# A change to a kernel

A Trainium2 kernel in raw Bass. Each change is traced through the code before it is run; then its result is given, and at the end why.

## The inputs

From the reference program:

~~~python
D_MODEL = 1024
BATCH = 1
SEQ = 1024
DEPTH = 2
DEC_BATCH = 8
DEC_SEQ = 1
PAST_LEN = 8192
PAGE_SIZE = 128
D_MIX = D_MODEL
S5_WIDTH = D_MIX // 4
S5_GROUP = 16
S5_GROUPS = S5_WIDTH // S5_GROUP
S5_STATE = 64
S5_DT_MIN = 1e-3
S5_DT_MAX = 1e-1
MLA_HEADS = 8
MLA_NOPE = 64
MLA_ROPE = 32
MLA_V = 64
MLA_WIDTH = MLA_HEADS * MLA_V
MLA_Q_LORA = D_MODEL // 4
MLA_KV_LORA = D_MODEL // 8
MLA_SCALE = (MLA_NOPE + MLA_ROPE) ** -0.5
ROPE_THETA = 10000.0
GLA_HEADS = 4
GLA_WIDTH = D_MIX - S5_WIDTH - MLA_WIDTH
GLA_DV = GLA_WIDTH // GLA_HEADS
GLA_DK = GLA_DV // 2
GLA_GATE_RANK = 16
GLA_GATE_NORM = 16.0
GLA_CHUNK = 64
D_FF = 11 * D_MODEL // 4
CONV_W = 3
QBLOCK = 128
RMS_EPS = 1e-6
NEG_INF = -1e30
IN_SPLITS = (S5_WIDTH, MLA_Q_LORA, MLA_KV_LORA, MLA_ROPE, GLA_HEADS * GLA_DK, GLA_HEADS * GLA_DK, GLA_WIDTH, GLA_GATE_RANK, GLA_WIDTH)
D_IN = sum(IN_SPLITS)
kernel_name = 'hymba_style_s5_mla_gla_convglu_step'
~~~

The reference program's inputs, by name, type and shape:

~~~text
x_prompt: float32 [1, 1024, 1024]
x_sample: float32 [8, 1, 1024]
cache_mla_ckv: float32 [2, 640, 128, 128]
cache_mla_krope: float32 [2, 640, 128, 32]
page_table: int32 [8, 64]
state_s5: float32 [2, 8, 16, 64, 2]
state_gla: float32 [2, 8, 4, 32, 64]
state_ffn_conv: float32 [2, 8, 2, 2816]
norm_mix_g: float32 [2, 1024]
w_in: float32 [2, 1024, 1456]
s5_a_re: float32 [2, 16, 64]
s5_a_im: float32 [2, 16, 64]
s5_log_dt: float32 [2, 16]
s5_b_re: float32 [2, 16, 64, 16]
s5_b_im: float32 [2, 16, 64, 16]
s5_c_re: float32 [2, 16, 16, 64]
s5_c_im: float32 [2, 16, 16, 64]
s5_d: float32 [2, 256]
s5_w_glu: float32 [2, 256, 256]
s5_b_glu: float32 [2, 256]
mla_q_norm_g: float32 [2, 256]
mla_w_qb: float32 [2, 256, 768]
mla_kv_norm_g: float32 [2, 128]
mla_w_uk: float32 [2, 128, 8, 64]
mla_w_uv: float32 [2, 128, 8, 64]
gla_w_gate: float32 [2, 16, 128]
gla_b_gate: float32 [2, 128]
gla_norm_g: float32 [2, 256]
w_out: float32 [2, 1024, 1024]
norm_ffn_g: float32 [2, 1024]
w_ffn_in: float32 [2, 1024, 5632]
ffn_conv_w: float32 [2, 3, 2816]
ffn_conv_b: float32 [2, 2816]
w_ffn_out: float32 [2, 2816, 1024]
norm_final_g: float32 [1024]
~~~

## The kernel

This version passes the check below. Parts that the changes do not touch are left out, as marked.

~~~python
import math
import concourse.bass as bass
from concourse import mybir
F32 = mybir.dt.float32
F32R = mybir.dt.float32r
I32 = mybir.dt.int32
U32 = mybir.dt.uint32
ALU = mybir.AluOpType
ACT = mybir.ActivationFunctionType
AX = mybir.AxisListType.X
P = 128
D_MODEL = 1024
SEQ = 1024
DEPTH = 2
SAMPLES = 8
PAST_LEN = 8192
PAGE = 128
TOKENS = SEQ + SAMPLES
# ... lines 19 to 25 left out
HEADS, NOPE, ROPE, V_DIM, LATENT, Q_LORA = 8, 64, 32, 64, 128, 256
MLA_SCALE = (NOPE + ROPE) ** -0.5
GLA_HEADS, GLA_DK, GLA_DV, GLA_RANK, GLA_CHUNK = 4, 32, 64, 16, 64
GLA_NORM = 16.0
D_FF = 2816
FT = D_FF // P
EPS = 1e-6
NEG = -1e30
QT = SEQ // P
# ... lines 35 to 53 left out
    def __init__(self, eng, sem, base=0):
        self.eng, self.sem, self.base, self.n = eng, sem, base, 0
    def link(self, ins):
        self.n += 1
        ins.then_inc(self.sem, 1)
        self.eng.wait_ge(self.sem, self.base + self.n)
V_MIX, V_FFN, V_FIN, V_CW, V_CB, V_D, V_BGLU, V_QN, V_KVN, V_BG, V_GN = 0, 8, 16, 24, 90, 112, 114, 116, 118, 119, 120
def n3(t):
    return t.rearrange("p (n j) -> p n j", n=NSPLIT)
class Trunk:
    def __init__(self, nc, I, O, scratch):
        self.nc, self.I, self.O, self.scratch = nc, I, O, scratch
        self.sems = []
        sb = self.sb
        self.xT = sb("xT", [P, KT, TOKENS])
        base = (nc.sbuf_base + 31) // 32 * 32
        self.hc = sb("hc", [P, KT, TOKENS])
        self.big = sb("big", [P, FT * TOKENS])
        self.wring = sb("wring", [P, 3 * D_FF])
        at = lambda name, shape, word, dt=F32R: nc.alloc_sbuf_tensor_at(name, shape, dt, offset=base + 4 * word)
        two = lambda name, shape, words: [at(f"{name}{i}", shape, w) for i, w in enumerate(words)]
# ... lines 75 to 89 left out
        self.inW = [at(f"inW{i}", [P, 2 * n], big_at + w) for i, (w, n) in enumerate(zip(self.in_words, (D_MODEL, D_MODEL, D_MODEL, P)))]
        assert tail + 6 * D_MODEL <= KT * TOKENS + FT * TOKENS + 3 * D_FF
        self.cst = sb("cst", [P, CONST_COLS])
        self.rstd = sb("rstd", [P, TOKENS])
        self.s5par = sb("s5par", [P, 40, S5_GROUPS])
        self.vec = sb("vec", [P, 160])
        self.cbufT = sb("cbufT", [P, FT, 16])
        self.gtail = sb("gtail", [P, FT, 10])
# ... lines 98 to 103 stand in the diff
    def sem(self, name):
        s = self.nc.alloc_semaphore(name)
        self.sems.append(s)
        return s
    def end_stage(self):
        self.nc.clear_and_free_semaphores(self.sems)
        self.nc.all_engine_barrier()
        self.sems = []
    def C(self, name, w=None):
        a, n = CONST_AT[name]
        return self.cst[:, a:a + (w or n)]
    def T(self, i, n=1):
        return self.big[:, i * TOKENS:(i + n) * TOKENS]
    def W(self, a, n):
        return self.wring[:, a:a + n]
    def V(self, c, n=1):
        return self.vec[:, c:c + n]
    def psn(self, b):
        return self.ps[:, b:b + NSPLIT, 0:NCOL]
    def product(self, pe, bank, pairs, ready=None):
        last = None
        for k, (lhsT, rhs) in enumerate(pairs):
            if ready:
                ready(k)
            for n in range(NSPLIT):
                last = pe.matmul(self.ps[0:lhsT.shape[1], bank + n, 0:NCOL], lhsT, rhs[:, n * NCOL:(n + 1) * NCOL],
                                 start=(k == 0), stop=(k == len(pairs) - 1))
        return last
    def split_product(self, pe, bank, terms, ready=None):
        last = None
        for k, (wh, wl, xh, xl) in enumerate(terms):
            if ready:
                ready(k)
            for i, (w, x) in enumerate(((wh, xh), (wl, xh), (wh, xl))):
                for n in range(NSPLIT):
                    last = pe.matmul(self.ps[:, bank + n, 0:NCOL], w, x[:, n * NCOL:(n + 1) * NCOL],
# ... lines 140 to 145 left out
    def setup(self):
        nc, I, ps, xT, hc, big, vec, cst, idx_f = self.nc, self.I, self.ps, self.xT, self.hc, self.big, self.vec, self.cst, self.idx_f
        ident = self.C("ident", P)
# ... lines 149 to 161 left out
        with nc.Block() as block:
# ... lines 163 to 185 left out
            def _(act):
                act.wait_ge(z_tr, 1)
                act.activation(xT[:, :, SEQ:TOKENS], ps[:, 4, 0:64].rearrange("p (k b) -> p k b", b=8), ACT.Copy).then_inc(z_xs, 1)
                for k in range(KT):
                    act.wait_ge(z_tr, 2 * k + 2)
                    act.activation(xT[:, k, 0:512], ps[:, 2 * k % 4, :], ACT.Copy).then_inc(z_ev[0], 1)
                    if k < KT - 1:
# ... lines 193 to 197 left out
                        act.activation(self.rstd[:, :] if k == 0 else square[k % 2], xT[:, k, :], ACT.Square).then_inc(z_sq, 1)
            @block.vector
            def _(dve):
# ... lines 201 to 216 left out
                s.link(dve.tensor_tensor(picked, picked, self.C("page_of").unsqueeze(1).to_broadcast([P, pages // PAGES_GATHER, PAGES_GATHER]), ALU.mult))
                page = self.W(2 * pages, pages // PAGES_GATHER)
                s.link(dve.reduce_sum(page, picked, AX))
                page = page.rearrange("p (b g) -> p b g", b=SAMPLES)
                rope_row = idx_f[:, 0:LAPS, :]
                s.link(dve.tensor_scalar(rope_row.rearrange("p g b -> p b g"), page, float(ROWS_PAGE), self.C("row"), ALU.mult, ALU.add))
                for half in range(2):
                    dve.tensor_scalar(idx_f[:, LAPS + half:LAPS + GATHERS:2, :], rope_row, 2.0, float(half), ALU.mult, ALU.add).then_inc(z_dve, 1)
    def project(self):
# ... lines 226 to 231 stand in the diff
        a_sq = self.sem("a_sq")
        a_stat = self.sem("a_stat")
        a_var = self.sem("a_var")
        a_sd = self.sem("a_sd")
        a_h = self.sem("a_h")
        a_l = self.sem("a_l")
        a_prep = self.sem("a_prep")
# ... lines 239 to 245 left out
        tiles = [(9, [(C_CQ, P, 0)]), (10, [(C_CQ + P, P, 0)]), (11, [(C_CKV, P, 0)]),
# ... lines 247 to 249 left out
                 (8, [(C_GLOW, GLA_RANK, 0)])]
# ... lines 251 to 260 left out
        w_in = L("w_in").rearrange("(k p) n -> p k n", p=P)
        ones, ident = C("ones"), C("ident", P)
# ... lines 263 to 278 left out
        b256 = lambda a: a.unsqueeze(2).to_broadcast([P, S5_GROUPS, S5_CH])
        sg, nsg = C("sign"), C("nsign")
        with nc.Block() as block:
            @block.gpsimd
            def _(pool):
                rows = L("s5_a_re").rearrange("g p -> p g"), L("s5_a_im").rearrange("g p -> p g")
                par_in = {"LR": rows[0], "LI": rows[1]}
# ... lines 286 to 290 left out
                pool.dma_start(par("DT"), L("s5_log_dt").partition_broadcast(P)).then_inc(a_s5in, 16)
                b_re, b_im = (L(x).rearrange("g p c -> p g c") for x in ("s5_b_re", "s5_b_im"))
# ... lines 293 to 295 left out
                c_re, c_im = (L(x).rearrange("g c p -> (g c) p") for x in ("s5_c_re", "s5_c_im"))
# ... lines 297 to 300 left out
                for dst, name, k in ((V_FFN, "norm_ffn_g", KT), (V_D, "s5_d", 2), (V_BGLU, "s5_b_glu", 2),
                                     (V_QN, "mla_q_norm_g", 2), (V_KVN, "mla_kv_norm_g", 1), (V_BG, "gla_b_gate", 1),
                                     (V_GN, "gla_norm_g", 2), (V_CB, "ffn_conv_b", FT)):
                    pool.dma_start(V(dst, k), L(name).rearrange("(k p) -> p k", p=P)).then_inc(a_s5in, 16)
                for i in range(3):
                    pool.dma_start(V(V_CW + FT * i, FT), L("ffn_conv_w")[i].rearrange("(k p) -> p k", p=P)).then_inc(a_s5in, 16)
            S5_IN = 16 * (5 + 4 + 8 + 8 + 3)
# ... lines 308 to 313 stand in the diff
                        sp.wait_ge(a_mm, before[-1] + 1)
                    if home[m] == 2:
# ... lines 316 to 321 stand in the diff
                self.product(pe, 3, [(ones, rstd[:, :]), (ones, T(0))]).then_inc(a_stat, 1)
                for m, (dst, parts) in enumerate(tiles):
                    pe.wait_ge(a_wl, m + 1)
                    if m == 1:
                        pe.wait_ge(a_var, 1)
                    if m >= 2:
                        pe.wait_ge(a_ev, m - 1)
                    for k in range(KT):
                        if m == 0:
                            pe.wait_ge(a_l, k + 1)
                        wH, wL = slot(m, "H")[:, k, :], slot(m, "L")[:, k, :]
# ... lines 333 to 337 left out
                    if m == 4:
                        pe.wait_ge(a_s5in, S5_IN)
                        for o in range(2):
                            for j in range(2):
                                last = pe.transpose(ps[:, 6 + o, j * P:(j + 1) * P], craw[:, o, j, :], ident)
                        last.then_inc(a_ct, 1)
            @block.scalar
            def _(act):
# ... lines 346 to 348 left out
                act.activation(T(0), xT[:, KT - 1, :], ACT.Square).then_inc(a_sq, 1)
                act.wait_ge(a_vec, 16)
                def high(k):
                    act.activation(self.inH[:, k, :], xT[:, k, :], ACT.Copy, scale=V(V_MIX + k)).then_inc(a_h, 1)
# ... lines 353 to 359 left out
                act.activation(rstd[:, :], rstd[:, :], ACT.Sqrt).then_inc(a_sd, 1)
                def functions(n):
                    act.wait_ge(a_s5z, n)
                    if n == 1:
                        act.activation(par("dt"), par("DT"), ACT.Exp).then_inc(a_s5e, 1)
                    elif n == 2:
                        act.activation(par("er"), par("x"), ACT.Exp).then_inc(a_s5e, 1)
# ... lines 367 to 374 left out
            def _(dve):
                s = Steps(dve, a_dve)
                TT, TS, STT = dve.tensor_tensor, dve.tensor_scalar, dve.scalar_tensor_tensor
                def low_weights(m):
                    dve.wait_ge(a_wh, m + 1)
                    TT(slot(m, "L"), slot(m, "raw"), slot(m, "H"), ALU.subtract).then_inc(a_wl, 1)
                def low(k):
                    dve.wait_ge(a_h, k + 1)
                    STT(self.inL[:, k, :], xT[:, k, :], V(V_MIX + k), self.inH[:, k, :], ALU.mult, ALU.subtract).then_inc(a_l, 1)
                def drain(m):
                    dve.wait_ge(a_mm, m + 1)
                    TT(n3(T(tiles[m][0])[0:cols[m], :]), self.psn(3 * (m % 2))[0:cols[m]], n3(rstd[0:cols[m], :]), ALU.mult).then_inc(a_ev, 1)
# ... lines 387 to 481 left out
                TS(n3(rstd[:, :]), self.psn(3), 1.0 / D_MODEL, EPS, ALU.mult, ALU.add).then_inc(a_var, 1)
# ... lines 483 to 519 left out
    def s5(self):
        nc, ps, hc, big = self.nc, self.ps, self.hc, self.big
        L, T, V, C, W, par = self.of_layer, self.T, self.V, self.C, self.W, self.par
        ident, half_swap = C("ident", P), C("half_swap")
# ... lines 524 to 556 left out
        X = big[:, R1 + 4112:R1 + 4112 + 16 * XW].rearrange("p (g k) -> p g k", g=16)
# ... lines 558 to 582 left out
        with nc.Block() as block:
            @block.sync
            def _(sp):
                sp.dma_start(wglu, L("s5_w_glu").rearrange("(k p) c -> p k c", p=P)).then_inc(b_in, 16)
                sp.dma_start(hraw, L("state_s5").rearrange("b g p r -> (b g) (p r)")).then_inc(b_in, 16)
# ... lines 588 to 603 left out
                for m in range(2):
                    rows = sy[m * P:(m + 1) * P]
                    sp.dma_start(yT[:, m, 0:SEQ].rearrange("p (t k) -> p t k", t=S5_STEP), rows[:, :, SAMPLES:YW]).then_inc(b_yt, 16)
                    sp.dma_start(yT[:, m, SEQ:TOKENS], rows[:, 0, 0:SAMPLES]).then_inc(b_yt, 16)
                sp.wait_ge(b_hrow, 2)
                sp.dma_start(L("new_s5_sample").rearrange("b g p r -> (b g) (p r)"), hrow[:, 0, :]).then_inc(b_out, 16)
                sp.dma_start(L("new_s5_prompt").rearrange("b g p r -> (b g) (p r)"), hrow[0:16, 1, :]).then_inc(b_out, 16)
# ... lines 611 to 616 left out
            def _(pe):
# ... lines 618 to 626 left out
                for t in range(S5_STEP):
                    if t == 6:
                        pe.wait_ge(b_ke, 2)
                    bank = (5, 6, 7, 1)[t // 2]
# ... lines 631 to 676 left out
                pe.transpose(ps[0:16, 6, P:2 * P], h1[:, 0:16], ident).then_inc(b_ht, 1)
                pe.wait_ge(b_ge, 4)
                pe.wait_ge(b_ye, 6)
                for m in range(2):
                    self.product(pe, 3 * m, [(wglu[:, k, m * P:(m + 1) * P], yT[:, k, :]) for k in range(2)]).then_inc(b_g, 1)
            @block.scalar
            def _(act):
# ... lines 684 to 720 left out
                for m in range(2):
                    act.wait_ge(b_g, m + 1)
                    act.activation(n3(sgm[:, m * TOKENS:(m + 1) * TOKENS]), self.psn(3 * m), ACT.Sigmoid, bias=V(V_BGLU + m)).then_inc(b_sg, 1)
            @block.vector
            def _(dve):
                s = Steps(dve, b_dve)
                STT, TT = dve.scalar_tensor_tensor, dve.tensor_tensor
# ... lines 728 to 757 left out
                def back(q):
                    TT(ta, quarter(w, q), quarter(turn_c, q), ALU.mult)
                    dve.wait_ge(b_sf, q + 1)
                    s.link(TT(tb, ps[:, SWAP_W[q], :], quarter(turn_s, q), ALU.mult))
                    TT(H[:, 4 * q:4 * q + 4, SAMPLES + 1:HW], ta.rearrange("p (g k) -> p g k", g=4),
                       tb.rearrange("p (g k) -> p g k", g=4), ALU.add).then_inc(b_h, 1)
                    dve.wait_ge(b_h, q + 1)
                forward(0)
                forward(1)
                back(0)
                forward(2)
                back(1)
                forward(3)
                back(2)
                back(3)
                b8 = lambda x: x.unsqueeze(2).to_broadcast([P, 16, SAMPLES])
# ... lines 774 to 779 left out
                for m in range(2):
                    STT(yT[:, m, 0:SEQ].rearrange("p (t k) -> p t k", t=S5_STEP),
                        T(m)[:, 0:SEQ].rearrange("p (k t) -> p t k", t=S5_STEP), V(V_D + m),
                        yT[:, m, 0:SEQ].rearrange("p (t k) -> p t k", t=S5_STEP), ALU.mult, ALU.add).then_inc(b_du, 1)
                    STT(yT[:, m, SEQ:TOKENS], T(m)[:, SEQ:TOKENS], V(V_D + m), yT[:, m, SEQ:TOKENS], ALU.mult, ALU.add).then_inc(b_du, 1)
# ... lines 785 to 790 left out
    def gla(self):
        nc, ps, hc, big = self.nc, self.ps, self.hc, self.big
        L, T, V, C, W = self.of_layer, self.T, self.V, self.C, self.W
        ident, gmask, hblock = C("ident", P), C("gla_mask"), C("head_block")
        c_in = self.sem("c_in")
        c_z = self.sem("c_z")
        c_act = self.sem("c_act")
        c_dve = self.sem("c_dve")
        c_pre = self.sem("c_pre")
# ... lines 800 to 806 stand in the diff
        c_o = self.sem("c_o")
        c_var = self.sem("c_var")
        c_sd = self.sem("c_sd")
        c_on = self.sem("c_on")
        c_ot = self.sem("c_ot")
        c_fin = self.sem("c_fin")
        c_vs = self.sem("c_vs")
        c_vb = self.sem("c_vb")
# ... lines 815 to 821 stand in the diff
        RING = 6
        at = [0]
# ... lines 824 to 835 stand in the diff
        s0 = take(512).rearrange("p (b v) -> p b v", b=8)
        vb = take(512).rearrange("p (b v) -> p b v", b=8)
        snbd = take(2048).rearrange("p (b c) -> p b c", b=8)
        qs = take(64)
        SC = GLA_DK ** -0.5
        NB = QT
# ... lines 842 to 850 stand in the diff
                    sp.dma_start(vb[32 * h:32 * h + 32], self.scratch["gla_v"][:, 64 * h:64 * h + 64].partition_broadcast(32)).then_inc(c_vb, 16)
                sp.wait_ge(c_sn, 1)
                sp.dma_start(L("new_gla_sample").rearrange("b h d v -> (h d) b v"), s0).then_inc(c_out, 16)
                sp.wait_ge(c_st, 2 * NB + 1)
                for h in range(GLA_HEADS):
                    sp.dma_start(L("new_gla_prompt")[0, h], S[2 * NB % RING][32 * h:32 * h + 32, 64 * h:64 * h + 64]).then_inc(c_out, 16)
# ... lines 857 to 871 stand in the diff
                            t = 2 * q + j
                            last = pe.transpose(ps[:, 3 + q, j * 256 + m * P:j * 256 + (m + 1) * P], T(4 + m)[:, t * P:(t + 1) * P], ident)
                    last.then_inc(c_tr, 1)
# ... lines 875 to 906 stand in the diff
                    last.then_inc(c_o, 1)
                def third(n):
                    pe.wait_ge(c_on, n + 1)
                    if n >= 2:
                        pe.wait_ge(c_fin, n - 1)
                    w = P if n < NB else SAMPLES
                    for m in range(2):
                        last = pe.transpose(ps[:, 6 + n % 2, m * P:m * P + w], osb[n % 2][0:w, m * P:(m + 1) * P], ident[0:w, 0:w])
                    last.then_inc(c_ot, 1)
                first(0)
                for n in range(NB):
                    if n + 1 < NB:
                        first(n + 1)
                    second(n)
# ... lines 921 to 927 stand in the diff
                last.then_inc(c_o, 1)
                third(NB - 1)
                third(NB)
# ... lines 931 to 942 stand in the diff
                    act.activation(vt[:, 2 * q:2 * q + 2, :].rearrange("p t c -> p (t c)"), ps[:, 3 + q, :], ACT.Copy).then_inc(c_tre, 1)
                act.wait_ge(c_tr, 5)
                act.activation(vt[0:8, 8, :], ps[0:8, 7, 0:256], ACT.Copy).then_inc(c_tre, 1)
# ... lines 946 to 1007 stand in the diff
                        dve.wait_ge(c_o, n - 1)
                    TT(attm[n % 2], ps[:, n % 2, :].rearrange("p (h i) -> p h i", h=4), gmask.unsqueeze(1).to_broadcast([P, 4, P]),
# ... lines 1010 to 1034 stand in the diff
                                   ALU.mult, ALU.mult)
                    last.then_inc(c_fin, 1)
                front(0)
# ... lines 1038 to 1048 stand in the diff
        L, T, V, C, W = self.of_layer, self.T, self.V, self.C, self.W
        ident, ones, swap, causal = C("ident", P), C("ones"), C("rope_swap"), C("causal")
        d_tab = self.sem("d_tab")
        d_sq = self.sem("d_sq")
        d_ss = self.sem("d_ss")
        d_var = self.sem("d_var")
        d_sd = self.sem("d_sd")
        d_sw = self.sem("d_sw")
# ... lines 1057 to 1084 left out
        at = [1344]
        def take(n):
            at[0] += n
            return W(at[0] - n, n)
# ... lines 1089 to 1094 left out
        st = W(256, 16)
        self.qs = qs = W(1024, 64).rearrange("p (b h) -> p b h", b=8)
        self.qr = qr = W(1088, 64).rearrange("p (b h) -> p b h", b=8)
        self.ckv_s, self.kpe_s, self.ct_s = W(1184, 8), self.wring[0:ROPE, 1192:1200], self.wring[0:8, 1200:1328]
        vt = big[:, 5 * TOKENS:5 * TOKENS + QT * 512].rearrange("p (t c) -> p t c", t=QT)
# ... lines 1100 to 1137 left out
        with nc.Block() as block:
            @block.sync
            def _(sp):
# ... lines 1141 to 1156 left out
                sp.dma_start(wuv, L("mla_w_uv").rearrange("l h n -> l (h n)")).then_inc(e_wv, 16)
                weights(1)
                sp.wait_ge(d_tre, 5)
                sp.dma_start(L("new_ckv_prompt").rearrange("b g p c -> p (b g) c"), ct[:, 0:QT, :]).then_inc(d_out, 16)
                sp.dma_start(L("new_ckv_sample").rearrange("b s c -> (b s) c"), ct[0:SAMPLES, QT, :]).then_inc(d_out, 16)
                sp.dma_start(L("new_krope_prompt").rearrange("b g p c -> p (b g) c"), kt[:, 0:QT, :]).then_inc(d_out, 16)
                sp.dma_start(L("new_krope_sample").rearrange("b s c -> (b s) c"), kt[0:SAMPLES, QT, :]).then_inc(d_out, 16)
# ... lines 1164 to 1183 left out
            def _(pe):
                pe.wait_ge(d_sq, 1)
                self.product(pe, 3, [(ones, T(15))]).then_inc(d_ss, 1)
                pe.wait_ge(d_sq, 3)
                self.product(pe, 0, [(ones, T(13)), (ones, T(14))]).then_inc(d_ss, 1)
                pe.wait_ge(d_var, 2)
                self.product(pe, 0, [(swap, T(12))]).then_inc(d_sw, 1)
# ... lines 1191 to 1196 left out
                pe.transpose(ps[0:8, 5, 0:P], T(11)[:, SEQ:TOKENS], ident).then_inc(d_tr, 1)
# ... lines 1198 to 1201 left out
                pe.transpose(ps[0:8, 7, 0:ROPE], T(4)[0:ROPE, SEQ:TOKENS], ident[0:ROPE, 0:ROPE]).then_inc(d_tr, 1)
                def step(p, j):
                    k, w = step_of[p, j], p % 2
                    if p == 0:
                        bank = 2 + k % 6
                        if k >= 6:
                            drained(pe, k - 6)
                    else:
                        bank = 7
# ... lines 1211 to 1303 left out
            def _(act):
                for dst, src in ((15, 11), (13, 9), (14, 10)):
                    act.activation(T(dst), T(src), ACT.Square).then_inc(d_sq, 1)
                act.wait_ge(d_var, 1)
                act.activation(r2, r2, ACT.Sqrt).then_inc(d_sd, 1)
                act.wait_ge(d_var, 2)
                act.activation(rstd[:, :], rstd[:, :], ACT.Sqrt).then_inc(d_sd, 1)
# ... lines 1311 to 1322 left out
                def drain(p, j):
                    k, w = step_of[p, j], p % 2
                    bank = 2 + k % 6 if p == 0 else 7
# ... lines 1326 to 1336 left out
                def exponentials(u):
# ... lines 1338 to 1342 left out
                    act.activation(prob[u % 2][:, 0:n], ps[:, 2 * (u % 2):2 * (u % 2) + 2, :].rearrange("p b n -> p (b n)")[:, 0:n],
                                   ACT.Exp, bias=st[:, u % 2:u % 2 + 1], scale=MLA_SCALE,
                                   accum_out=st[:, 2 + u % 2:3 + u % 2]).then_inc(e_p, 1)
                def output(u):
# ... lines 1347 to 1349 left out
                    act.activation(otok[p % 2][:, q, z * V_DIM:(z + 1) * V_DIM], ps[:, 6, 0:V_DIM], ACT.Copy,
                                   scale=st[:, 4 + u % 2:5 + u % 2]).then_inc(e_oe, 1)
# ... lines 1352 to 1355 left out
                for t in range(0, QT, 2):
                    act.wait_ge(e_vm, t + 1)
                    act.activation(vt[:, t, :], ps[:, 4, :], ACT.Copy).then_inc(e_va, 1)
# ... lines 1359 to 1375 left out
            def _(dve):
                TT, TS, STT = dve.tensor_tensor, dve.tensor_scalar, dve.scalar_tensor_tensor
                dve.wait_ge(d_ss, 1)
                TS(n3(r2), self.psn(3), 1.0 / LATENT, EPS, ALU.mult, ALU.add).then_inc(d_var, 1)
                dve.wait_ge(d_ss, 2)
                TS(n3(rstd[:, :]), self.psn(0), 1.0 / Q_LORA, EPS, ALU.mult, ALU.add).then_inc(d_var, 1)
# ... lines 1382 to 1384 left out
                STT(T(11), T(11), V(V_KVN), r2, ALU.mult, ALU.mult).then_inc(d_n, 1)
# ... lines 1386 to 1392 left out
                for m in range(2):
                    STT(T(9 + m), T(9 + m), V(V_QN + m), rstd[:, :], ALU.mult, ALU.mult).then_inc(d_n, 1)
                def drain(p, j):
                    k, w = step_of[p, j], p % 2
                    bank = 2 + k % 6 if p == 0 else 7
                    dve.wait_ge(e_ax, k + 1)
                    if j == 0:
                        dve.tensor_copy(wukT[0:64, 0, :], ps[0:64, bank, 0:P])
                        dve.tensor_copy(wukT[0:64, 1, :], ps[64:128, bank, 0:P]).then_inc(e_xd, 1)
                    elif j < 10:
# ... lines 1403 to 1407 left out
                        else:
                            for z in range(2):
                                rows = slice(ROPE * z, ROPE * z + ROPE)
# ... lines 1411 to 1422 left out
                def maxima(u):
# ... lines 1424 to 1431 left out
                    TS(st[:, u % 2:u % 2 + 1], st[:, 6 + u % 2:7 + u % 2], -MLA_SCALE, None, ALU.mult).then_inc(e_nb, 1)
                def reciprocals(u):
# ... lines 1434 to 1436 left out
                    dve.reciprocal(st[:, 4 + u % 2:5 + u % 2], st[:, 2 + u % 2:3 + u % 2]).then_inc(e_r, 1)
# ... lines 1438 to 1450 left out
                for t in range(1, QT, 2):
                    dve.wait_ge(e_vm, t + 1)
                    dve.tensor_copy(vt[:, t, :], ps[:, 5, :]).then_inc(e_vd, 1)
# ... lines 1454 to 1462 left out
    def mla_sample(self):
        nc, ps, hc, big = self.nc, self.ps, self.hc, self.big
        L, T, V, C, W = self.of_layer, self.T, self.V, self.C, self.W
        ident = C("ident", P)
# ... lines 1467 to 1485 left out
        at = {"big": 0, "wring": 1344}
        def take(n, where="wring"):
            a = at[where]
            at[where] = a + n
            assert at[where] <= {"big": FT * TOKENS, "wring": 3 * D_FF}[where]
            return (big if where == "big" else self.wring)[:, a:a + n]
# ... lines 1492 to 1513 left out
        st = take(32)
# ... lines 1515 to 1523 left out
        S_BANK, V_BANK, RING = 3, (5, 6), ((0, 1), (2, 7))
# ... lines 1525 to 1548 left out
        with nc.Block() as block:
            @block.sync
            def _(sp):
                sp.dma_start(wuv, L("mla_w_uv").rearrange("l h n -> l (h n)")).then_inc(f_wuv, 16)
# ... lines 1553 to 1667 left out
            def _(act):
                def clear(kind, x, k):
                    r = order[kind, x, k]
                    act.wait_ge(f_t, r + 1)
                    act.activation(held(kind, x, k, 0), ps[:, RING[r % len(RING)][0], :], ACT.Copy).then_inc(f_ea, 1)
# ... lines 1673 to 1706 left out
            def _(dve):
                TT, TS, STT = dve.tensor_tensor, dve.tensor_scalar, dve.scalar_tensor_tensor
# ... lines 1709 to 1716 left out
                for b in range(SAMPLES):
                    z, i = b // 4, b % 4
                    rows = slice(ROPE * i, ROPE * i + ROPE)
# ... lines 1720 to 1726 left out
                TS(px, px, mine_max, None, ALU.is_ge).then_inc(f_sd, 1)
# ... lines 1728 to 1735 left out
                def clear(kind, x, k):
                    r = order[kind, x, k]
                    dve.wait_ge(f_t, r + 1)
                    dve.tensor_copy(held(kind, x, k, 1), ps[:, RING[r % len(RING)][1], :]).then_inc(f_ed, 1)
                def maximum(g, c):
                    dve.wait_ge(f_s, 2 * g + c + 1)
                    dve.reduce_max(mx[c], ps[:, S_BANK + c, :], AX).then_inc(f_mx, 1)
                def bounds(g):
# ... lines 1744 to 1748 left out
                    TS(nb[g % 2], new, -MLA_SCALE, None, ALU.mult).then_inc(f_nb, 1)
                def update(g):
# ... lines 1751 to 1754 left out
                    STT(acc[z], acc[z], alpha[z], ps[:, V_BANK[z], 0:P], ALU.mult, ALU.add).then_inc(f_oc, 1)
# ... lines 1756 to 1782 left out
                for z in range(2):
                    rows = slice(64 * z, 64 * z + 64)
# ... lines 1785 to 1864 left out
    def ffn(self):
        nc, ps, xT, hc, rstd = self.nc, self.ps, self.xT, self.hc, self.rstd
        L, V, C, vec = self.of_layer, self.V, self.C, self.vec
        ident, ones = C("ident", P), C("ones")
# ... lines 1869 to 1911 left out
        LINKS = 5
# ... lines 1913 to 1929 left out
        with nc.Block() as block:
# ... lines 1931 to 2057 left out
            def _(dve):
                TT, TS, STT = dve.tensor_tensor, dve.tensor_scalar, dve.scalar_tensor_tensor
# ... lines 2060 to 2076 left out
                s0 = Steps(dve, g_dve)
                s0.link(dve.reciprocal(rstd[:, :], rstd[:, :]))
                dve.wait_ge(g_ce, 2)
                def up(i, parity):
                    for t in range(2):
                        f = 2 * i + t
                        last = last_pair(i) and t == 1
                        st = Steps(dve, g_dve, f * LINKS + 1)
# ... lines 2085 to 2128 left out
    def final(self):
        nc, ps, xT, hc, big, rstd = self.nc, self.ps, self.xT, self.hc, self.big, self.rstd
        C, V = self.C, self.V
        ident, ones = C("ident", P), C("ones")
# ... lines 2133 to 2140 left out
        tiles = [(t, P if t < QT else SAMPLES) for t in range(QT + 1)]
        RING = 3
# ... lines 2143 to 2264 left out
    I = {n: nc.dram_tensor(f"in_{n}", a.shape, mybir.dt.from_np(a.dtype), kind="ExternalInput").ap() for n, a in arrays.items()}
# ... lines 2266 to 2273 left out
~~~

## The check

Each version is built for the chip and then run in the instruction-level simulator with its race detector on. The run must end, and the outputs must be finite and agree with the reference within bounds. A version can fail by a data race, a semaphore race, a deadlock, NaN or inf, wrong values, a read of memory that it has not written, or a refusal by the build. The simulator fills memory that was never written with NaN and refuses most reads of bytes that still belong to an earlier tile.

## Change 1, to the kernel above

~~~diff
--- before.py
+++ after.py
@@ -98,6 +98,7 @@
         self.idx_f = sb("idx_f", [P, LAPS + GATHERS, SAMPLES])
         self.idx_i = sb("idx_i", [P, LAPS + GATHERS, SAMPLES], I32)
         self.small = sb("small", [P, 64])
+        self.wg = sb("wg", [GLA_RANK, P])
         self.ps = nc.alloc_psum_tensor("ps", [P, 8, 512], F32)
     def sb(self, name, shape, dt=F32):
         return self.nc.alloc_sbuf_tensor(name, shape, dt)
@@ -226,6 +227,7 @@
         nc, ps, xT, hc, rstd, wring, s5par = self.nc, self.ps, self.xT, self.hc, self.rstd, self.wring, self.s5par
         L, T, V, C = self.of_layer, self.T, self.V, self.C
         a_vec = self.sem("a_vec")
+        a_gate = self.sem("a_gate")
         a_w = [self.sem(f"a_w{i}") for i in range(4)]
         a_wh = self.sem("a_wh")
         a_wl = self.sem("a_wl")
@@ -308,6 +310,7 @@
             @block.sync
             def _(sp):
                 sp.dma_start(V(V_MIX, KT), L("norm_mix_g").rearrange("(k p) -> p k", p=P)).then_inc(a_vec, 16)
+                sp.dma_start(self.wg[:, :], L("gla_w_gate")).then_inc(a_gate, 16)
                 for m, (_, parts) in enumerate(tiles):
                     before = [j for j in range(m) if home[j] == home[m]]
                     if before:
@@ -316,6 +319,7 @@
                         sp.wait_ge(a_prep, 1)
                     for src, n, at in parts:
                         sp.dma_start(slot(m, "raw")[:, :, at:at + n], w_in[:, :, src:src + n]).then_inc(a_w[home[m]], 16)
+                sp.wait_ge(a_gate, 16)
             @block.tensor
             def _(pe):
                 pe.wait_ge(a_sq, 1)
@@ -800,7 +804,8 @@
         c_tr = self.sem("c_tr")
         c_tre = self.sem("c_tre")
         c_zero = self.sem("c_zero")
-        c_pad = self.sem("c_pad")
+        c_min = self.sem("c_min")
+        c_oc = self.sem("c_oc")
         c_att = self.sem("c_att")
         c_attm = self.sem("c_attm")
         c_st = self.sem("c_st")
@@ -815,7 +820,7 @@
         c_sn = self.sem("c_sn")
         c_sb = self.sem("c_sb")
         c_out = self.sem("c_out")
-        b, E, e2, ke, kl = T(14), T(13), T(15), T(16), T(17)
+        b, E, ke, kl = T(14), T(13), T(16), T(17)
         qe = T(15)
         vt = big[:, 18 * TOKENS:18 * TOKENS + 9 * 256].rearrange("p (t c) -> p t c", t=9)
         klt = T(21)[:, 0:SEQ].rearrange("p (t c) -> p t c", t=QT)
@@ -824,12 +829,8 @@
         def take(n):
             at[0] += n
             return W(at[0] - n, n)
-        wg = take(P)
-        qe4 = [take(512).rearrange("p (h i) -> p h i", h=4) for _ in range(2)]
-        qpad = [take(256).rearrange("p (z i) -> p z i", z=2) for _ in range(2)]
         attm = [take(512).rearrange("p (h i) -> p h i", h=4) for _ in range(2)]
         S = [take(256) for _ in range(RING)]
-        um = take(256)
         osb = [take(256) for _ in range(2)]
         sq = take(256)
         st = take(8)
@@ -842,9 +843,8 @@
         with nc.Block() as block:
             @block.sync
             def _(sp):
-                sp.dma_start(wg[0:GLA_RANK, :], L("gla_w_gate")).then_inc(c_in, 16)
                 sp.dma_start(s0, L("state_gla").rearrange("b h d v -> (h d) b v")).then_inc(c_in, 16)
-                sp.wait_ge(c_tre, 7)
+                sp.wait_ge(c_tre, 5)
                 sp.dma_start(self.scratch["gla_v"], vt[0:SAMPLES, 8, :]).then_inc(c_vs, 16)
                 sp.wait_ge(c_vs, 16)
                 for h in range(GLA_HEADS):
@@ -857,15 +857,12 @@
                 sp.wait_ge(c_out, 16 * 5)
             @block.gpsimd
             def _(pool):
-                for x in qe4 + qpad:
-                    pool.memset(x, 0.0)
                 pool.memset(S[0], 0.0)
                 pool.memset(qs, 0.0)
                 pool.memset(snbd, 0.0).then_inc(c_zero, 1)
             @block.tensor
             def _(pe):
-                pe.wait_ge(c_in, 32)
-                self.product(pe, 0, [(wg[0:GLA_RANK, :], T(8)[0:GLA_RANK, :])]).then_inc(c_z, 1)
+                self.product(pe, 0, [(self.wg[:, :], T(8)[0:GLA_RANK, :])]).then_inc(c_z, 1)
                 for q in range(4):
                     for j in range(2):
                         for m in range(2):
@@ -875,32 +872,41 @@
                 for m in range(2):
                     last = pe.transpose(ps[0:8, 7, m * P:(m + 1) * P], T(4 + m)[:, SEQ:TOKENS], ident)
                 last.then_inc(c_tr, 1)
-                pe.wait_ge(c_pre, 5)
-                pe.wait_ge(c_tre, 2)
+                pe.wait_ge(c_zero, 1)
+                pe.wait_ge(c_min, 1)
+                pe.wait_ge(c_tre, 1)
+                for bank in (2, 3):
+                    pe.matmul(ps[:, bank, :], S[0][:, 0:P], C("chunk_reset")[:, 0:512], start=True, stop=True)
+                pe.wait_ge(c_pre, 4)
+                pe.wait_ge(c_tre, 3)
                 for q in range(2):
                     for j in range(4):
-                        last = pe.transpose(ps[:, 3 + q, j * P:(j + 1) * P], kl[:, (4 * q + j) * P:(4 * q + j + 1) * P], ident)
+                        last = pe.transpose(ps[:, 4 + q, j * P:(j + 1) * P], kl[:, (4 * q + j) * P:(4 * q + j + 1) * P], ident)
                     last.then_inc(c_tr, 1)
+                pe.wait_ge(c_pre, 5)
                 pe.wait_ge(c_tre, 7)
                 def first(n):
                     if n >= 2:
                         pe.wait_ge(c_attm, n - 1)
-                    if n >= 1:
-                        pe.wait_ge(c_st, 2 * n + 1)
+                        pe.wait_ge(c_st, 2 * n - 1)
                     for z in range(2):
-                        pe.matmul(ps[:, 2 + z, (n % 2) * 256:(n % 2 + 1) * 256], klt[64 * z:64 * z + 64, n, :], vt[64 * z:64 * z + 64, n, :],
-                                  start=True, stop=True)
-                    pe.wait_ge(c_pad, n + 1)
-                    pe.matmul(ps[:, n % 2, :], ke[:, n * P:(n + 1) * P], qe4[n % 2].rearrange("p h i -> p (h i)"),
-                              start=True, stop=True).then_inc(c_att, 1)
+                        for h in range(GLA_HEADS):
+                            pe.matmul(ps[32 * h:32 * h + 32, 2 + n % 2, 256 * z + 64 * h:256 * z + 64 * h + 64],
+                                      klt[64 * z:64 * z + 64, n, 32 * h:32 * h + 32], vt[64 * z:64 * z + 64, n, 64 * h:64 * h + 64],
+                                      start=True, stop=True)
+                    for h in range(GLA_HEADS):
+                        rows = slice(32 * h, 32 * h + 32)
+                        last = pe.matmul(ps[:, n % 2, h * P:(h + 1) * P], ke[rows, n * P:(n + 1) * P], qe[rows, n * P:(n + 1) * P],
+                                         start=True, stop=True)
+                    last.then_inc(c_att, 1)
                 def second(n):
                     pe.wait_ge(c_attm, n + 1)
                     pe.wait_ge(c_st, 2 * n + 2)
                     if n >= 2:
-                        pe.wait_ge(c_on, n - 1)
-                    o = ps[:, 4 + n % 2, 0:256]
-                    pe.matmul(o, qpad[n % 2][:, 0, :], S[(2 * n) % RING], start=True, stop=False)
-                    pe.matmul(o, qpad[n % 2][:, 1, :], S[(2 * n + 1) % RING], start=False, stop=False)
+                        pe.wait_ge(c_oc, n - 1)
+                    for z in range(2):
+                        pe.matmul(ps[64 * z:64 * z + 64, 4 + n % 2, 0:256], qe[:, n * P + 64 * z:n * P + 64 * z + 64], S[(2 * n + z) % RING],
+                                  start=True, stop=False)
                     for h in range(GLA_HEADS):
                         last = pe.matmul(ps[:, 4 + n % 2, 64 * h:64 * h + 64], attm[n % 2][:, h, :], vt[:, n, 64 * h:64 * h + 64],
                                          start=False, stop=(h == 3))
@@ -921,7 +927,7 @@
                     if n >= 1:
                         third(n - 1)
                 pe.wait_ge(c_sb, 1)
-                pe.wait_ge(c_on, NB - 1)
+                pe.wait_ge(c_oc, NB - 1)
                 for i in range(SAMPLES):
                     last = pe.matmul(ps[0:SAMPLES, 4 + NB % 2, 0:256], qs.rearrange("p (b c) -> p b c", b=8)[:, i, :], snbd[:, i, :],
                                      start=(i == 0), stop=(i == SAMPLES - 1))
@@ -931,12 +937,10 @@
             @block.scalar
             def _(act):
                 act.wait_ge(c_z, 1)
-                act.activation(n3(T(14)), self.psn(0), ACT.Identity, bias=V(V_BG)).then_inc(c_act, 1)
+                act.activation(n3(T(15)), self.psn(0), ACT.Abs, bias=V(V_BG)).then_inc(c_act, 1)
                 act.wait_ge(c_act, 1)
-                act.activation(T(15), T(14), ACT.Abs).then_inc(c_act, 1)
+                act.activation(T(15), T(15), ACT.Exp, scale=-1.0).then_inc(c_act, 1)
                 act.wait_ge(c_act, 2)
-                act.activation(T(15), T(15), ACT.Exp, scale=-1.0).then_inc(c_act, 1)
-                act.wait_ge(c_act, 3)
                 act.activation(T(15), T(15), ACT.Ln, bias=1.0).then_inc(c_act, 1)
                 for q in range(4):
                     act.wait_ge(c_tr, q + 1)
@@ -946,62 +950,59 @@
                 act.wait_ge(c_pre, 1)
                 act.activation(E, b, ACT.Exp).then_inc(c_act, 1)
                 act.wait_ge(c_pre, 2)
-                act.activation(e2, b, ACT.Exp, scale=-1.0).then_inc(c_act, 1)
                 act.activation(kl, kl, ACT.Exp).then_inc(c_act, 1)
+                act.activation(ke, b, ACT.Exp, scale=-1.0).then_inc(c_act, 1)
                 for q in range(2):
                     act.wait_ge(c_tr, 6 + q)
-                    act.activation(klt[:, 4 * q:4 * q + 4, :].rearrange("p t c -> p (t c)"), ps[:, 3 + q, :], ACT.Copy).then_inc(c_tre, 1)
+                    act.activation(klt[:, 4 * q:4 * q + 4, :].rearrange("p t c -> p (t c)"), ps[:, 4 + q, :], ACT.Copy).then_inc(c_tre, 1)
                 for m in range(2):
                     act.activation(T(6 + m), T(6 + m), ACT.Silu).then_inc(c_act, 1)
-                act.wait_ge(c_zero, 1)
-                act.wait_ge(c_pre, 4)
-                def spread(n):
+                for n in range(NB + 1):
+                    w = P if n < NB else SAMPLES
+                    act.wait_ge(c_o, n + 1)
+                    if n >= 1:
+                        act.wait_ge(c_var, n)
                     if n >= 2:
-                        act.wait_ge(c_o, n - 1)
-                    t = n * P
-                    for h in range(GLA_HEADS):
-                        act.activation(qe4[n % 2][32 * h:32 * h + 32, h, :], qe[32 * h:32 * h + 32, t:t + P], ACT.Copy)
-                    act.activation(qpad[n % 2][:, 0, 0:64], qe[:, t:t + 64], ACT.Copy)
-                    act.activation(qpad[n % 2][:, 1, 64:128], qe[:, t + 64:t + 128], ACT.Copy).then_inc(c_pad, 1)
-                spread(0)
-                spread(1)
-                for n in range(NB + 1):
+                        act.wait_ge(c_ot, n - 1)
+                    act.activation(osb[n % 2][0:w], ps[0:w, 4 + n % 2, 0:256], ACT.Copy)
+                    act.activation(sq[0:w], ps[0:w, 4 + n % 2, 0:256], ACT.Square).then_inc(c_oc, 1)
                     act.wait_ge(c_var, n + 1)
-                    w = P if n < NB else SAMPLES
                     act.activation(st[0:w, 0:4], st[0:w, 0:4], ACT.Sqrt).then_inc(c_sd, 1)
-                    if n + 2 < NB:
-                        spread(n + 2)
             @block.vector
             def _(dve):
                 s = Steps(dve, c_dve)
                 TT, TS, STT = dve.tensor_tensor, dve.tensor_scalar, dve.scalar_tensor_tensor
-                dve.wait_ge(c_act, 4)
-                s.link(TS(T(13), T(14), 0.0, None, ALU.min))
-                s.link(TT(T(13), T(13), T(15), ALU.subtract))
-                s.link(TS(T(13), T(13), 1.0 / GLA_NORM, None, ALU.mult))
-                dve.tensor_tensor_scan(b, C("chunk_reset"), T(13), 0.0, ALU.mult, ALU.add).then_inc(c_pre, 1)
+                dve.wait_ge(c_act, 1)
+                TS(n3(E), self.psn(0), V(V_BG), 0.0, ALU.add, ALU.min).then_inc(c_min, 1)
+                dve.wait_ge(c_min, 1)
+                s.link(TS(E, E, 1.0 / GLA_NORM, None, ALU.mult))
+                dve.wait_ge(c_act, 3)
+                s.link(STT(E, T(15), -1.0 / GLA_NORM, E, ALU.mult, ALU.add))
+                dve.tensor_tensor_scan(b, C("chunk_reset"), E, 0.0, ALU.mult, ALU.add).then_inc(c_pre, 1)
                 dve.wait_ge(c_pre, 1)
                 ch = lambda t: t[:, 0:SEQ].rearrange("p (c i) -> p c i", i=GLA_CHUNK)
                 dve.memset(kl[:, SEQ:TOKENS], 0.0)
                 TT(ch(kl), ch(b)[:, :, 63:64].to_broadcast([P, 16, 64]), ch(b), ALU.subtract).then_inc(c_pre, 1)
-                dve.wait_ge(c_act, 7)
-                TT(ke, T(3), e2, ALU.mult).then_inc(c_pre, 1)
-                dve.wait_ge(c_pre, 3)
+                dve.wait_ge(c_act, 4)
                 STT(qe, T(2), SC, E, ALU.mult, ALU.mult).then_inc(c_pre, 1)
+                dve.wait_ge(c_act, 5)
                 TT(kl, T(3), kl, ALU.mult).then_inc(c_pre, 1)
+                dve.wait_ge(c_act, 6)
+                TT(ke, T(3), ke, ALU.mult).then_inc(c_pre, 1)
                 dve.wait_ge(c_zero, 1)
-                s.link(TS(qs[:, 0:64:9], T(2)[:, SEQ:TOKENS], SC, None, ALU.mult))
-                dve.wait_ge(c_act, 9)
-                dve.wait_ge(c_vb, 64)
-                b64 = lambda t: t.unsqueeze(2).to_broadcast([P, 8, 64])
-                s.link(TT(s0, s0, b64(E[:, SEQ:TOKENS]), ALU.mult))
-                s.link(TT(vb, vb, b64(T(3)[:, SEQ:TOKENS]), ALU.mult))
-                TT(s0, s0, vb, ALU.add).then_inc(c_sn, 1)
-                dve.wait_ge(c_sn, 1)
-                for h in range(GLA_HEADS):
-                    last = dve.tensor_copy(snbd[32 * h:32 * h + 32, :, 64 * h:64 * h + 64], s0[32 * h:32 * h + 32])
-                last.then_inc(c_sb, 1)
                 dve.sem_inc(c_st, 1)
+                def sample():
+                    s.link(TS(qs[:, 0:64:9], T(2)[:, SEQ:TOKENS], SC, None, ALU.mult))
+                    dve.wait_ge(c_in, 16)
+                    dve.wait_ge(c_vb, 64)
+                    b64 = lambda t: t.unsqueeze(2).to_broadcast([P, 8, 64])
+                    s.link(TT(s0, s0, b64(E[:, SEQ:TOKENS]), ALU.mult))
+                    s.link(TT(vb, vb, b64(T(3)[:, SEQ:TOKENS]), ALU.mult))
+                    TT(s0, s0, vb, ALU.add).then_inc(c_sn, 1)
+                    dve.wait_ge(c_sn, 1)
+                    for h in range(GLA_HEADS):
+                        last = dve.tensor_copy(snbd[32 * h:32 * h + 32, :, 64 * h:64 * h + 64], s0[32 * h:32 * h + 32])
+                    last.then_inc(c_sb, 1)
                 def front(n):
                     dve.wait_ge(c_att, n + 1)
                     if n >= 2:
@@ -1010,25 +1011,24 @@
                        ALU.mult).then_inc(c_attm, 1)
                     for z in range(2):
                         c = 2 * n + z
-                        s.link(TT(um, ps[:, 2 + z, (n % 2) * 256:(n % 2 + 1) * 256], hblock, ALU.mult))
                         end = c * GLA_CHUNK + GLA_CHUNK - 1
-                        STT(S[(c + 1) % RING], S[c % RING], E[:, end:end + 1], um, ALU.mult, ALU.add).then_inc(c_st, 1)
+                        STT(S[(c + 1) % RING], S[c % RING], E[:, end:end + 1], ps[:, 2 + n % 2, 256 * z:256 * z + 256],
+                            ALU.mult, ALU.add).then_inc(c_st, 1)
                         dve.wait_ge(c_st, c + 2)
-                def back(n):
+                def variance(n):
                     w = P if n < NB else SAMPLES
-                    dve.wait_ge(c_o, n + 1)
-                    if n >= 2:
-                        dve.wait_ge(c_ot, n - 1)
-                    o, o4 = osb[n % 2][0:w], osb[n % 2][0:w].rearrange("p (h v) -> p h v", h=4)
-                    s.link(dve.tensor_copy(o, ps[0:w, 4 + n % 2, 0:256]))
-                    s.link(TT(sq[0:w], o, o, ALU.mult))
+                    dve.wait_ge(c_oc, n + 1)
                     s.link(dve.tensor_reduce(st[0:w, 0:4], sq[0:w].rearrange("p (h v) -> p h v", h=4), AX, ALU.add))
                     TS(st[0:w, 0:4], st[0:w, 0:4], 1.0 / GLA_DV, EPS, ALU.mult, ALU.add).then_inc(c_var, 1)
+                def normalize(n):
+                    w = P if n < NB else SAMPLES
+                    o4 = osb[n % 2][0:w].rearrange("p (h v) -> p h v", h=4)
                     dve.wait_ge(c_sd, n + 1)
                     s.link(dve.reciprocal(st[0:w, 0:4], st[0:w, 0:4]))
                     TT(o4, o4, st[0:w, 0:4].unsqueeze(2).to_broadcast([w, 4, 64]), ALU.mult).then_inc(c_on, 1)
                 def gate(n):
                     dve.wait_ge(c_ot, n + 1)
+                    dve.wait_ge(c_act, 8)
                     w = P if n < NB else SAMPLES
                     for m in range(2):
                         last = STT(hc[:, 6 + m, n * P:n * P + w], ps[:, 6 + n % 2, m * P:m * P + w], V(V_GN + m), T(6 + m)[:, n * P:n * P + w],
@@ -1038,11 +1038,15 @@
                 for n in range(NB):
                     if n + 1 < NB:
                         front(n + 1)
-                    back(n)
+                    variance(n)
                     if n >= 1:
                         gate(n - 1)
-                back(NB)
+                    normalize(n)
+                    if n == 3:
+                        sample()
+                variance(NB)
                 gate(NB - 1)
+                normalize(NB)
                 gate(NB)
     def mla_prompt(self):
         nc, ps, hc, rstd, big = self.nc, self.ps, self.hc, self.rstd, self.big
~~~

### Trace

1. Hunks in order.
- Adds SBUF tile `self.wg` [16,128].
- Adds `a_gate`; `project` loads `wg` on SP and waits for 16 at its end.
- `gla`: drops `c_pad`; adds `c_min`, `c_oc`; drops `e2`, `wg`, `qe4`, `qpad`, `um`.
- SP's `c_tre` wait goes from 7 to 5, and `c_in` has one DMA.
- Pool zeroes only `S[0]`, `qs`, `snbd`.
- PE: fills banks 2 and 3, moves the `klt` transposes to banks 4 and 5, uses per-head matmuls in `first` and two column halves in `second`, and waits on `c_oc`.
- ACT: Abs straight from PSUM, new order of exponentials, drains output banks into `osb` and `sq`.
- DVE: new gate arithmetic, `sample()` deferred to n=3, `back` split into `variance` and `normalize`.

2. Is `wg` loaded before it is read? `sp.dma_start(self.wg[:, :], ...)` and `sp.wait_ge(a_gate, 16)` sit in `project`. The stage ends with `all_engine_barrier`. PE reads it in `gla`, with K=16 on both operands. Layer 1 reloads it after layer 0's `gla`. The tile costs 512 bytes per partition; CONST_COLS is left out, so the total cannot be formed. The ring buffers only shrink.

3. Gate arithmetic. The product fills banks 0-2, `c_z`=1. ACT writes |z+b| to T(15), `c_act`=1. DVE waits for that before reading the same banks, so the two readers do not collide. E=min(z+b,0), `c_min`=1. E is scaled, and after `c_act` 3 `STT(E, T(15), -1/16, E)` gives min/16 - ln/16, the old value. Each in-place step is linked. The scan writes b, `c_pre`=1. The operand forms are one PSUM tensor and an SBUF pointer scalar, legal on VectorE.

4. Exponentials. `c_act`: Abs 1, Exp 2, Ln 3, E 4, kl 5, ke 6, Silu 7 and 8. `c_pre`: scan 1, kl difference 2, qe 3, kl 4, ke 5. E is overwritten by ACT after `c_pre` 1, when the scan has read it. DVE takes E at 4, kl at 5, ke at 6. qe overwrites T(15) after ACT's Ln and after the linked STT. PE waits for 4 before transposing kl and for 5 before using ke. The counts match.

5. Bank fill. `S[0]` is zero after `c_zero`; it multiplies `chunk_reset`, so 512 columns on 128 partitions become zero. Bank 2 is free at `c_min`, bank 3 at `c_tre` 1. Bank 4 was drained at `c_tre` 2 and bank 5 at 3, before the kl transposes. `c_tr` reaches 6 and 7, and ACT drains the same banks 4 and 5 to `c_tre` 6 and 7.

6. Do the removed masks leave wrong off-diagonal data? In `first`, head h writes partitions 32h to 32h+31 and columns 256z+64h onward 64. A start flag clears bits, not data, as the Trainium skill's page on PSUM states; the unwritten zeros survive every trip. DVE then reads 256 columns: a diagonal block plus zeros, equal to the old `um`. No group here accumulates, so clearing neighbours' bits loses nothing.

7. `second`. z=0 starts quadrants 0-1, z=1 starts quadrants 2-3, all 256 columns. The four attention matmuls then add with start=False over 128 partitions. Every bit is set, and a start in one pair of quadrants does not clear the other pair. The values equal the padded form.

8. PE row tiles. The z=0 and z=1 products use rows 0-63 and 64-127 and now share bank `2 + n % 2` and quadrants; formerly they had separate banks. The four `ke[rows]` matmuls use row tiles 0, 32, 64, 96 and share bank `n % 2`. The Trainium skill's PSUM page says such writes from different row tiles can collide on silicon. They touch disjoint columns and issue in one queue. The check is the simulator; nothing printed shows it flags PE against PE. This stays an open risk. Start partitions 0/32/64/96 are legal tile positions.

9. Reuse of banks 0-3. first(0) and first(1) need no reader. first(2) waits for `c_attm` 1 and `c_st` 3: the initial increment plus front(0)'s two. first(7) waits for `c_attm` 6 and `c_st` 13, which front(5) gives (1+12). Both match the last reader. The S ring: front(n) waits for `c_o` n-1, so second(n-2), the last reader of slot 2n-4, is finished.

10. Output drain. ACT n waits for `c_o` n+1, `c_var` n (sq read) and, from n=2, `c_ot` n-1 (osb transposed). Square increments `c_oc`; the preceding Copy is older on the strict FIFO. second(2) waits for `c_oc` 1 and reuses bank 4; the sample product waits for `c_oc` 7, meaning n=6 of bank 4 is read.

11. Deadlock? n=0: first(0), first(1), front(0), front(1), second(0), ACT 0, variance(0), sqrt, normalize(0). n=4: front(5) needs `c_o` 4 from second(3); variance(4) needs ACT 4, which needs `c_ot` 3 from third(2). gate(3) needs third(3), which needs `c_on` 4 from normalize(3), already issued, and `c_fin` 2. At the end variance(8) needs the sample product, which needs `c_sb`, set in `sample()` at n=3. gate(7) needs third(7), served by normalize(7). No cycle.

12. `sample()`: `c_in` 16 is the s0 load; `c_vb` 64 is four broadcasts following the scratch store. vt[...,8,:] is the fifth `c_tre` increment, so waiting for 5 suffices. E, T(2), T(3) are not rewritten before n=3. snbd and qs follow `c_zero`.

13. Does `st` race? Is normalize(n)'s last read complete before variance(n+1) writes it? For early n, the waits in front(n+2) cover it. At normalize(6) to variance(7), and normalize(7) to variance(8), no semaphore stands between. It is write after read on one VectorE queue; the stated same-engine hazard is read after write. ACT's sqrt is fenced by `c_var` and `c_sd`. A strict detector could object, which lowers confidence.

14. `gate` now waits for `c_act` 8, covering both Silu results.

15. Weighing. Values, counts and liveness come out whole. The riskiest new access is the mask-free read of banks 2 and 3, closed by the zero fill `for bank in (2, 3)` behind `c_min` and `c_tre` 1. Remaining doubts are the row tiles sharing a bank and the late `st` reuse. The forecast is a pass, with a race as the main alternative.

Verdict before the run: it passes the check (chance of passing: 66 in 100).

### Result

The version failed with a data race.

~~~text
PsumBankConflict: PSUM bank conflict (core 0): PE WRITE(ps) and the earlier PE WRITE(ps) both use PSUM bank 2, partitions 0-31, and nothing orders them: the earlier instruction is PE instruction #1162 and engine PE is only synchronized with PE instructions through #1161. PSUM collision: two Tensor Engine matmuls from different row tiles (stationary operands at SBUF partitions 0 and 64, tiling mode 64x32) write the same PSUM bank quadrant (partitions 0-31 and 0-31) without ordering. The PE array runs different row tiles of one tiling mode concurrently; on trn2 this is NRT error 1004 (PSUM_COLLISION) at 4 or more fp32 columns per matmul and silently wrong sums at 1-2 columns.
Prior Instruction I-2569 :  PE Matmult wait:S[c_tre]>=7 out=[dt.float32@ps_set+1024:[[4096, 32], [1, 64]]] in=[dt.float32@big_set+18576:[[22704, 64], [1, 64]], dt.float32@big_set+21672:[[22704, 64], [1, 32]]] start_tensor_calc=True stop_tensor_calc=True tile_size=(64, 32) tile_position=(0, 0) 
Current Instruction I-2573 :  PE Matmult out=[dt.float32@ps_set+1280:[[4096, 32], [1, 64]]] in=[dt.float32@big_set+1471632:[[22704, 64], [1, 64]], dt.float32@big_set+1474728:[[22704, 64], [1, 32]]] start_tensor_calc=True stop_tensor_calc=True tile_size=(64, 32) tile_position=(64, 0) 
~~~

## Trying a fix

Step 8 found it. In `first(0)`, I-2569 (position (0, 0), z=0) and I-2573 ((64, 0), z=1) both write bank 2, partitions 0-31. The four `ke[rows]` products repeat the slip in bank `n % 2`. A repair must make PE wait wherever the row tile changes.

~~~diff
--- before.py
+++ after.py
@@ -807,4 +807,5 @@
         c_min = self.sem("c_min")
         c_oc = self.sem("c_oc")
+        c_row = self.sem("c_row")
         c_att = self.sem("c_att")
         c_attm = self.sem("c_attm")
@@ -892,11 +893,17 @@
                     for z in range(2):
                         for h in range(GLA_HEADS):
-                            pe.matmul(ps[32 * h:32 * h + 32, 2 + n % 2, 256 * z + 64 * h:256 * z + 64 * h + 64],
-                                      klt[64 * z:64 * z + 64, n, 32 * h:32 * h + 32], vt[64 * z:64 * z + 64, n, 64 * h:64 * h + 64],
-                                      start=True, stop=True)
+                            last = pe.matmul(ps[32 * h:32 * h + 32, 2 + n % 2, 256 * z + 64 * h:256 * z + 64 * h + 64],
+                                             klt[64 * z:64 * z + 64, n, 32 * h:32 * h + 32], vt[64 * z:64 * z + 64, n, 64 * h:64 * h + 64],
+                                             start=True, stop=True)
+                        if z == 0:
+                            last.then_inc(c_row, 1)
+                            pe.wait_ge(c_row, 4 * n + 1)
                     for h in range(GLA_HEADS):
                         rows = slice(32 * h, 32 * h + 32)
                         last = pe.matmul(ps[:, n % 2, h * P:(h + 1) * P], ke[rows, n * P:(n + 1) * P], qe[rows, n * P:(n + 1) * P],
                                          start=True, stop=True)
+                        if h < GLA_HEADS - 1:
+                            last.then_inc(c_row, 1)
+                            pe.wait_ge(c_row, 4 * n + 2 + h)
                     last.then_inc(c_att, 1)
                 def second(n):
~~~

Each trip adds four increments: one after z=0 and three between heads. The waits 4n+1 to 4n+4 follow their own increments on PE, so they cannot deadlock. Reuse of a bank two trips later is already behind `c_attm` and `c_st`. Masks and padding stay out. The z wait relies on the last of four column tiles completing after the others. One more semaphore is needed, and the late reuse of `st` from step 13 may show next. Chance of passing: 72 in 100.

The patched version failed with a data race.

~~~text
RaceCondition: Single-core race (core 0)
WRITE(wring) without proper synchronization with prior op READ(wring) which is DVE instruction #435, but this WRITE is only synchronized with DVE instructions through #434.
Prior Instruction I-3081 : DVE TensorTensor wait:S[c_dve]>=19 out=[dt.float32@wring_set+2560:[[8448, 128], [1, 256]]] in=[dt.float32@wring_set+2560:[[8448, 128], [1, 256]], dt.float32@wring_set+3328:[[8448, 128], [1, 4], [0, 64]]] op=AluOpType.mult  update:S[c_on]++1
Current Instruction I-3083 : DVE TensorReduce wait:S[c_oc]>=8 out=[dt.float32@wring_set+3328:[[8448, 128], [1, 4]]] in=[dt.float32@wring_set+3072:[[8448, 128], [64, 4], [1, 64]]] op=AluOpType.add axis=AxisListType.X  update:S[c_dve]++1
~~~

### A second try, on top of the first

The bank conflict is gone; the run reaches a second fault that it hid, the one step 13 doubted. I-3081, DVE instruction #435, is the last product of `normalize(6)`: it reads `st` at wring_set+3328 and raises `c_on`. I-3083 is the reduction of `variance(7)`, which waits for `c_oc` 8 and overwrites those four words. The DVE is synchronized only through #434, the linked reciprocal. For earlier trips, `front(n + 2)` and its linked waits stand between the two; at n=6 the guard `n + 1 < NB` ends that. The split of `back` removed the linked copy and square that once separated them. `variance(8)` after `normalize(7)` has the same gap. A repair can make `variance(n)` wait for the product of `normalize(n - 1)`, whose count is `c_on` n.

~~~diff
--- before.py
+++ after.py
@@ -1026,4 +1026,6 @@
                     w = P if n < NB else SAMPLES
                     dve.wait_ge(c_oc, n + 1)
+                    if n >= 1:
+                        dve.wait_ge(c_on, n)
                     s.link(dve.tensor_reduce(st[0:w, 0:4], sq[0:w].rearrange("p (h v) -> p h v", h=4), AX, ALU.add))
                     TS(st[0:w, 0:4], st[0:w, 0:4], 1.0 / GLA_DV, EPS, ALU.mult, ALU.add).then_inc(c_var, 1)
~~~

`normalize(n - 1)` always precedes `variance(n)` on the DVE and raises `c_on` to n, so the wait is satisfiable and covers both tail trips. ACT's square root was already behind the read, through `c_var`. No count changes. The tail's `osb` and `sq` reuse is held by `c_ot` and `c_var`, and bank 4 by `c_oc` 7. What remains is a fault later in the trip or in values not yet compared. Chance of passing: 88 in 100.

The patched version passed the check.

The run confirms both orders under the race detector; the patched version was not run on a chip. The patch cures the faults and keeps the change's banks, giving up overlap between row tiles. "A repair must make PE wait wherever the row tile changes" is too strong: separate banks would also part the z products. "At n=6 the guard" should read trip 7, after `normalize(6)`. Whether both waits for the heads and z are required was not tested singly.

## Why change 1 failed

The deciding rule is in the first message and in the Trainium skill's PSUM page: different row tiles of one tiling mode may not write one bank and quadrant unordered, and disjoint columns do not help. The old kernel had row tiles 0 and 64 too, but used `ps[:, 2 + z, ...]`, one bank each. Its attention product read all 128 rows of the padded `qe4`, so it had a single row tile.

The second fault has its own rule: the detector wants a wait between a read and a later overwrite of the same bytes, even when both are on the DVE. Another wait of the DVE on its own later work can supply it, as it did on earlier trips.

On a chip. The row tiles would do harm: the page records error 1004 for such writes at four or more fp32 columns, and these have 64 and 128. For `st`, the stale reads that the skill's VectorE page reports on one engine are reads after writes; it reports none for this order.

The trace in hindsight. Step 8 went wrong. It found both sites and the page's rule, then set them aside: "They touch disjoint columns and issue in one queue" and "nothing printed shows it flags PE against PE". The rule is per bank and quadrant, so columns are irrelevant, and issue order does not keep row tiles apart. The check runs a race detector, so an unordered pair that the page calls a collision should have counted as a likely data race. The step even noted that the z products "formerly had separate banks". Step 15 then ranked the mask-free read above it.

Step 9's "first(0) and first(1) need no reader" covers earlier DVE readers and leaves the PE writes inside one call unordered.

Step 13 located the second fault exactly: no semaphore orders `normalize(6)` before `variance(7)`, or `normalize(7)` before `variance(8)`. It left the matter at "a strict detector could object", and the second run showed that it does, at the first of these. The patched version closes both with `dve.wait_ge(c_on, n)`.

To carry over. When a matmul is split by contraction rows, or its output bank index changes, list each matmul's row tile, bank and quadrants. Two different row tiles of one tiling mode in one bank and quadrant need a completion wait or an explicit drain between them, or separate banks, even with disjoint columns on one PE queue. When a routine is split or reordered, check at the last trips too that a wait still parts each read from the next overwrite; this detector asks for it on one engine as well.
